# Rebalancing SBUF between the weight-staging pool and the large operand pool, with two small helper tiles folded into existing storage

A Trainium2 kernel in Tile, reviewed for correctness before it was run.

## The reference

~~~python
import math
import jax, jax.numpy as jnp
from jax import lax
import numpy as np
D_MODEL = 2048
BATCH = 1
SEQ = 256
DEPTH = 2
HEAD_DIM = 128
ROPE_THETA = 10000.0
NORM_EPS = 1e-6
D_FF = 4 * D_MODEL
N_MIX_HEADS = D_MODEL // HEAD_DIM
MOBA_HEADS = N_MIX_HEADS // 2
MOBA_BLOCK = 256
MOBA_TOPK = 3
SWA_HEADS = N_MIX_HEADS - MOBA_HEADS
SWA_KV_HEADS = 2
SWA_WINDOW = 128
FOX_HEADS = N_MIX_HEADS // 2
FOX_Q_BLOCK = 128
NSA_HEADS = N_MIX_HEADS - FOX_HEADS
NSA_KV_HEADS = 2
NSA_CMP_LEN = 32
NSA_CMP_STRIDE = 16
NSA_SLC_BLOCK = 64
NSA_SLC_TOPK = 16
NSA_WINDOW = 512
BAND_BLOCK = 128
Q_CHUNK = 64
NEG_INF = -1e30
N_EVEN = (DEPTH + 1) // 2
N_ODD = DEPTH // 2
EVEN_WIDTHS = (MOBA_HEADS * HEAD_DIM,) * 3 + (SWA_HEADS * HEAD_DIM, SWA_KV_HEADS * HEAD_DIM, SWA_KV_HEADS * HEAD_DIM)
ODD_WIDTHS = ((FOX_HEADS * HEAD_DIM,) * 3 + (FOX_HEADS, NSA_HEADS * HEAD_DIM)
              + (NSA_KV_HEADS * HEAD_DIM,) * 6 + (NSA_HEADS * 3,))
EVEN_IN = sum(EVEN_WIDTHS)
ODD_IN = sum(ODD_WIDTHS)
MIX_OUT = N_MIX_HEADS * HEAD_DIM
kernel_name = 'hybrid_moba_swa_fox_nsa_trunk'
def rms_norm(x, g):
    xf = x.astype(jnp.float32)
    y = xf * lax.rsqrt(jnp.mean(xf * xf, axis=-1, keepdims=True) + NORM_EPS)
    return (y * g.astype(jnp.float32)).astype(x.dtype)
def rope_tables(seq, dim):
    inv = 1.0 / (ROPE_THETA ** (jnp.arange(0, dim, 2, dtype=jnp.float32) / dim))
    ang = jnp.arange(seq, dtype=jnp.float32)[:, None] * inv[None, :]
    return jnp.cos(ang), jnp.sin(ang)
def apply_rope(x, cos, sin):
    x1, x2 = jnp.split(x.astype(jnp.float32), 2, axis=-1)
    c = cos[None, :, None, :]
    s = sin[None, :, None, :]
    return jnp.concatenate([x1 * c - x2 * s, x1 * s + x2 * c], axis=-1).astype(x.dtype)
def masked_softmax(s, mask):
    s = jnp.where(mask, s, NEG_INF)
    m = jnp.max(s, axis=-1, keepdims=True)
    p = jnp.where(mask, jnp.exp(s - m), 0.0)
    return p / jnp.maximum(jnp.sum(p, axis=-1, keepdims=True), 1e-30)
def split_cols(a, widths):
    cuts = [int(v) for v in np.cumsum(widths)[:-1]]
    return jnp.split(a, cuts, axis=-1)
def heads(a, n):
    return a.reshape(a.shape[0], a.shape[1], n, HEAD_DIM)
def banded_attention(q, k, v, window, sinks):
    B, S, Hq, hd = q.shape
    Hkv = k.shape[2]
    G = Hq // Hkv
    nb = S // BAND_BLOCK
    n_prev = -(-(window - 1) // BAND_BLOCK)
    pad = n_prev * BAND_BLOCK
    def band(a):
        ap = jnp.pad(a, ((0, 0), (pad, 0), (0, 0), (0, 0))).reshape(B, nb + n_prev, BAND_BLOCK, Hkv, hd)
        return jnp.concatenate([ap[:, i:i + nb] for i in range(n_prev + 1)], axis=2)
    kb, vb = band(k), band(v)
    qb = q.reshape(B, nb, BAND_BLOCK, Hkv, G, hd)
    s = jnp.einsum('bnqhgd,bnkhd->bnhgqk', qb, kb, preferred_element_type=jnp.float32) * (hd ** -0.5)
    t = jnp.arange(nb)[:, None] * BAND_BLOCK + jnp.arange(BAND_BLOCK)[None, :]
    spos = (jnp.arange(nb)[:, None] - n_prev) * BAND_BLOCK + jnp.arange((n_prev + 1) * BAND_BLOCK)[None, :]
    mask = (spos[:, None, :] <= t[:, :, None]) & (spos[:, None, :] > t[:, :, None] - window) & (spos[:, None, :] >= 0)
    mask = mask[None, :, None, None]
    s = jnp.where(mask, s, NEG_INF)
    m = jnp.max(s, axis=-1, keepdims=True)
    if sinks is not None:
        sk = sinks.astype(jnp.float32).reshape(1, 1, Hkv, G, 1, 1)
        m = jnp.maximum(m, sk)
    p = jnp.where(mask, jnp.exp(s - m), 0.0)
    den = jnp.sum(p, axis=-1, keepdims=True)
    if sinks is not None:
        den = den + jnp.exp(sk - m)
    p = p / den
    o = jnp.einsum('bnhgqk,bnkhd->bnqhgd', p.astype(v.dtype), vb)
    return o.reshape(B, S, Hq, hd)
def moba_attention(q, k, v):
    B, S, H, hd = q.shape
    nb = -(-S // MOBA_BLOCK)
    sp = nb * MOBA_BLOCK
    kpad = jnp.pad(k, ((0, 0), (0, sp - S), (0, 0), (0, 0)))
    vpad = jnp.pad(v, ((0, 0), (0, sp - S), (0, 0), (0, 0)))
    kbt = kpad.reshape(B, nb, MOBA_BLOCK, H, hd).transpose(0, 3, 1, 2, 4)
    vbt = vpad.reshape(B, nb, MOBA_BLOCK, H, hd).transpose(0, 3, 1, 2, 4)
    kmean = jnp.mean(kbt.astype(jnp.float32), axis=3)
    topk = min(MOBA_TOPK, nb)
    scale = hd ** -0.5
    n_chunks = S // Q_CHUNK
    qc = q.reshape(B, n_chunks, Q_CHUNK, H, hd).transpose(1, 0, 2, 3, 4)
    bi = jnp.arange(B)[:, None, None, None]
    hi = jnp.arange(H)[None, None, :, None]
    blk = jnp.arange(nb)
    def step(args):
        ci, qi = args
        t = ci * Q_CHUNK + jnp.arange(Q_CHUNK)
        own = (ci * Q_CHUNK) // MOBA_BLOCK
        gate = jnp.einsum('bqhd,bhnd->bqhn', qi.astype(jnp.float32), kmean)
        gate = jnp.where(blk < own, gate, NEG_INF)
        _, idx = lax.top_k(gate, topk)
        valid = idx < own
        ks = kbt[bi, hi, idx]
        vs = vbt[bi, hi, idx]
        s_sel = jnp.einsum('bqhd,bqhnkd->bqhnk', qi, ks, preferred_element_type=jnp.float32) * scale
        s_sel = jnp.where(valid[..., None], s_sel, NEG_INF).reshape(B, Q_CHUNK, H, topk * MOBA_BLOCK)
        ko = lax.dynamic_slice_in_dim(kpad, own * MOBA_BLOCK, MOBA_BLOCK, axis=1)
        vo = lax.dynamic_slice_in_dim(vpad, own * MOBA_BLOCK, MOBA_BLOCK, axis=1)
        s_own = jnp.einsum('bqhd,bkhd->bqhk', qi, ko, preferred_element_type=jnp.float32) * scale
        kpos = own * MOBA_BLOCK + jnp.arange(MOBA_BLOCK)
        s_own = jnp.where((kpos[None, :] <= t[:, None])[None, :, None, :], s_own, NEG_INF)
        p = jax.nn.softmax(jnp.concatenate([s_sel, s_own], axis=-1), axis=-1)
        p_sel = p[..., :topk * MOBA_BLOCK].reshape(B, Q_CHUNK, H, topk, MOBA_BLOCK).astype(v.dtype)
        p_own = p[..., topk * MOBA_BLOCK:].astype(v.dtype)
        return jnp.einsum('bqhnk,bqhnkd->bqhd', p_sel, vs) + jnp.einsum('bqhk,bkhd->bqhd', p_own, vo)
    o = lax.map(step, (jnp.arange(n_chunks), qc))
    return o.transpose(1, 0, 2, 3, 4).reshape(B, S, H, hd)
def forgetting_attention(q, k, v, log_f):
    B, S, H, hd = q.shape
    scale = hd ** -0.5
    cum = jnp.cumsum(log_f, axis=1).transpose(0, 2, 1)
    n_blk = S // FOX_Q_BLOCK
    qb = q.reshape(B, n_blk, FOX_Q_BLOCK, H, hd).transpose(1, 0, 2, 3, 4)
    kpos = jnp.arange(S)
    def step(args):
        bi, qi = args
        t = bi * FOX_Q_BLOCK + jnp.arange(FOX_Q_BLOCK)
        cq = lax.dynamic_slice_in_dim(cum, bi * FOX_Q_BLOCK, FOX_Q_BLOCK, axis=2)
        s = jnp.einsum('bqhd,bkhd->bhqk', qi, k, preferred_element_type=jnp.float32) * scale
        s = s + cq[..., :, None] - cum[..., None, :]
        p = masked_softmax(s, kpos[None, :] <= t[:, None])
        return jnp.einsum('bhqk,bkhd->bqhd', p.astype(v.dtype), v)
    o = lax.map(step, (jnp.arange(n_blk), qb))
    return o.transpose(1, 0, 2, 3, 4).reshape(B, S, H, hd)
def nsa_compress(a, pos, w1, w2):
    B, S, H, hd = a.shape
    n_cmp = (S - NSA_CMP_LEN) // NSA_CMP_STRIDE + 1
    idx = jnp.arange(n_cmp)[:, None] * NSA_CMP_STRIDE + jnp.arange(NSA_CMP_LEN)[None, :]
    blocks = a[:, idx] + pos[:, None, :]
    flat = blocks.transpose(0, 1, 3, 2, 4).reshape(B, n_cmp, H, NSA_CMP_LEN * hd)
    return jax.nn.gelu(flat @ w1) @ w2
def nsa_compressed_selected(q, k_cmp, v_cmp, k_slc, v_slc):
    B, S, Hq, hd = q.shape
    Hkv = k_slc.shape[2]
    G = Hq // Hkv
    n_cmp = k_cmp.shape[1]
    n_slc = S // NSA_SLC_BLOCK
    topk = min(NSA_SLC_TOPK, n_slc)
    scale = hd ** -0.5
    cmp_end = jnp.arange(n_cmp) * NSA_CMP_STRIDE + NSA_CMP_LEN - 1
    c_start = jnp.arange(n_cmp)[:, None] * NSA_CMP_STRIDE
    s_start = jnp.arange(n_slc)[None, :] * NSA_SLC_BLOCK
    overlap = ((c_start < s_start + NSA_SLC_BLOCK) & (c_start + NSA_CMP_LEN > s_start)).astype(jnp.float32)
    ksb = k_slc.reshape(B, n_slc, NSA_SLC_BLOCK, Hkv, hd).transpose(0, 3, 1, 2, 4)
    vsb = v_slc.reshape(B, n_slc, NSA_SLC_BLOCK, Hkv, hd).transpose(0, 3, 1, 2, 4)
    bi = jnp.arange(B)[:, None, None, None]
    hi = jnp.arange(Hkv)[None, :, None, None]
    blk = jnp.arange(n_slc)
    n_chunks = S // Q_CHUNK
    qc = q.reshape(B, n_chunks, Q_CHUNK, Hkv, G, hd).transpose(1, 0, 2, 3, 4, 5)
    def step(args):
        ci, qi = args
        t = ci * Q_CHUNK + jnp.arange(Q_CHUNK)
        s_c = jnp.einsum('bqhgd,bnhd->bhgqn', qi, k_cmp, preferred_element_type=jnp.float32) * scale
        p_c = masked_softmax(s_c, cmp_end[None, :] <= t[:, None])
        o_c = jnp.einsum('bhgqn,bnhd->bqhgd', p_c.astype(v_cmp.dtype), v_cmp)
        imp = jnp.einsum('bhgqn,nj->bhqj', p_c, overlap)
        cur = (t // NSA_SLC_BLOCK)[:, None]
        forced = (blk == 0) | (blk == cur) | (blk == cur - 1)
        imp = jnp.where(forced, jnp.inf, imp)
        imp = jnp.where(blk > cur, -jnp.inf, imp)
        _, sel = lax.top_k(imp, topk)
        ks = ksb[bi, hi, sel]
        vs = vsb[bi, hi, sel]
        s_s = jnp.einsum('bqhgd,bhqnkd->bhgqnk', qi, ks, preferred_element_type=jnp.float32) * scale
        kpos = sel[..., None] * NSA_SLC_BLOCK + jnp.arange(NSA_SLC_BLOCK)
        m_s = (kpos <= t[:, None, None])[:, :, None]
        p_s = masked_softmax(s_s.reshape(B, Hkv, G, Q_CHUNK, topk * NSA_SLC_BLOCK),
                             m_s.reshape(B, Hkv, 1, Q_CHUNK, topk * NSA_SLC_BLOCK)).reshape(s_s.shape)
        o_s = jnp.einsum('bhgqnk,bhqnkd->bqhgd', p_s.astype(vs.dtype), vs)
        return o_c, o_s
    o_c, o_s = lax.map(step, (jnp.arange(n_chunks), qc))
    back = lambda o: o.transpose(1, 0, 2, 3, 4, 5).reshape(B, S, Hq, hd)
    return back(o_c), back(o_s)
def even_mixer(h, w_in, sinks, w_out, cos, sin):
    B, S, _ = h.shape
    qa, ka, va, qb, kb, vb = split_cols(h @ w_in, EVEN_WIDTHS)
    qa = apply_rope(heads(qa, MOBA_HEADS), cos, sin)
    ka = apply_rope(heads(ka, MOBA_HEADS), cos, sin)
    qb = apply_rope(heads(qb, SWA_HEADS), cos, sin)
    kb = apply_rope(heads(kb, SWA_KV_HEADS), cos, sin)
    oa = moba_attention(qa, ka, heads(va, MOBA_HEADS))
    ob = banded_attention(qb, kb, heads(vb, SWA_KV_HEADS), SWA_WINDOW, sinks)
    o = jnp.concatenate([oa.reshape(B, S, -1), ob.reshape(B, S, -1)], axis=-1)
    return o @ w_out
def odd_mixer(h, w_in, forget_b, k_pos, k_w1, k_w2, v_pos, v_w1, v_w2, w_out, cos, sin):
    B, S, _ = h.shape
    qc, kc, vc, fc, qd, kcmp, vcmp, kslc, vslc, kwin, vwin, gd = split_cols(h @ w_in, ODD_WIDTHS)
    log_f = jax.nn.log_sigmoid(fc.astype(jnp.float32) + forget_b.astype(jnp.float32))
    oc = forgetting_attention(heads(qc, FOX_HEADS), heads(kc, FOX_HEADS), heads(vc, FOX_HEADS), log_f)
    qd = apply_rope(heads(qd, NSA_HEADS), cos, sin)
    k_c = nsa_compress(apply_rope(heads(kcmp, NSA_KV_HEADS), cos, sin), k_pos, k_w1, k_w2)
    v_c = nsa_compress(heads(vcmp, NSA_KV_HEADS), v_pos, v_w1, v_w2)
    o_cmp, o_slc = nsa_compressed_selected(qd, k_c, v_c,
                                           apply_rope(heads(kslc, NSA_KV_HEADS), cos, sin),
                                           heads(vslc, NSA_KV_HEADS))
    o_win = banded_attention(qd, apply_rope(heads(kwin, NSA_KV_HEADS), cos, sin),
                             heads(vwin, NSA_KV_HEADS), NSA_WINDOW, None)
    g = jax.nn.sigmoid(gd.reshape(B, S, NSA_HEADS, 3).astype(jnp.float32)).astype(qd.dtype)
    od = g[..., 0:1] * o_cmp + g[..., 1:2] * o_slc + g[..., 2:3] * o_win
    o = jnp.concatenate([oc.reshape(B, S, -1), od.reshape(B, S, -1)], axis=-1)
    return o @ w_out
def setup_inputs(seed: int = 0) -> dict:
    key = jax.random.key(seed)
    ks = jax.random.split(key, 21)
    nrm = lambda k, shape, scale: jax.random.normal(k, shape, jnp.float32) * scale
    L, hd = NSA_CMP_LEN, HEAD_DIM
    return {
        'x': nrm(ks[0], (BATCH, SEQ, D_MODEL), 1.0),
        'c': nrm(ks[1], (BATCH, D_MODEL), 1.0),
        'norm_mix_g': 1.0 + nrm(ks[2], (DEPTH, D_MODEL), 0.02),
        'norm_mlp_g': 1.0 + nrm(ks[3], (DEPTH, D_MODEL), 0.02),
        'ada_w': nrm(ks[4], (DEPTH, D_MODEL, 6 * D_MODEL), 0.5 * D_MODEL ** -0.5),
        'ada_b': nrm(ks[5], (DEPTH, 6 * D_MODEL), 0.02),
        'mlp_up': nrm(ks[6], (DEPTH, D_MODEL, D_FF), D_MODEL ** -0.5),
        'mlp_down': nrm(ks[7], (DEPTH, D_FF, D_MODEL), D_FF ** -0.5),
        'even_w_in': nrm(ks[8], (N_EVEN, D_MODEL, EVEN_IN), D_MODEL ** -0.5),
        'even_sinks': nrm(ks[9], (N_EVEN, SWA_HEADS), 0.5),
        'even_w_out': nrm(ks[10], (N_EVEN, MIX_OUT, D_MODEL), MIX_OUT ** -0.5),
        'odd_w_in': nrm(ks[11], (N_ODD, D_MODEL, ODD_IN), D_MODEL ** -0.5),
        'fox_forget_b': 3.0 + nrm(ks[12], (N_ODD, FOX_HEADS), 0.5),
        'nsa_k_pos': nrm(ks[13], (N_ODD, L, hd), 0.1),
        'nsa_k_w1': nrm(ks[14], (N_ODD, L * hd, hd), (L * hd) ** -0.5),
        'nsa_k_w2': nrm(ks[15], (N_ODD, hd, hd), hd ** -0.5),
        'nsa_v_pos': nrm(ks[16], (N_ODD, L, hd), 0.1),
        'nsa_v_w1': nrm(ks[17], (N_ODD, L * hd, hd), (L * hd) ** -0.5),
        'nsa_v_w2': nrm(ks[18], (N_ODD, hd, hd), hd ** -0.5),
        'odd_w_out': nrm(ks[19], (N_ODD, MIX_OUT, D_MODEL), MIX_OUT ** -0.5),
        'final_norm_g': 1.0 + nrm(ks[20], (D_MODEL,), 0.02),
    }
def reference(x, c, norm_mix_g, norm_mlp_g, ada_w, ada_b, mlp_up, mlp_down, even_w_in, even_sinks,
              even_w_out, odd_w_in, fox_forget_b, nsa_k_pos, nsa_k_w1, nsa_k_w2, nsa_v_pos, nsa_v_w1,
              nsa_v_w2, odd_w_out, final_norm_g):
    S = x.shape[1]
    cos, sin = rope_tables(S, HEAD_DIM)
    cond = jax.nn.silu(c)
    for i in range(DEPTH):
        mod = cond @ ada_w[i] + ada_b[i]
        sh1, sc1, g1, sh2, sc2, g2 = [m[:, None, :] for m in jnp.split(mod, 6, axis=-1)]
        h = rms_norm(x, norm_mix_g[i]) * (1.0 + sc1) + sh1
        if i % 2 == 0:
            j = i // 2
            y = even_mixer(h, even_w_in[j], even_sinks[j], even_w_out[j], cos, sin)
        else:
            j = i // 2
            y = odd_mixer(h, odd_w_in[j], fox_forget_b[j], nsa_k_pos[j], nsa_k_w1[j], nsa_k_w2[j],
                          nsa_v_pos[j], nsa_v_w1[j], nsa_v_w2[j], odd_w_out[j], cos, sin)
        x = x + g1 * y
        h = rms_norm(x, norm_mlp_g[i]) * (1.0 + sc2) + sh2
        x = x + g2 * (jnp.square(jax.nn.relu(h @ mlp_up[i])) @ mlp_down[i])
    return rms_norm(x, final_norm_g)
_drawn_inputs = setup_inputs
def setup_inputs(seed=0):
    import zlib
    import numpy as np
    out = dict(_drawn_inputs(seed))
    spreads = {}
    factors = {'norm_mix_g': 8.0,
     'norm_mlp_g': 4.517,
     'even_sinks': 8.0,
     'fox_forget_b': 4.374,
     'nsa_k_pos': 26.855,
     'nsa_k_w1': 4.583,
     'nsa_k_w2': 4.388,
     'nsa_v_pos': 61.896,
     'final_norm_g': 8.14}
    for name, (base, spread) in spreads.items():
        noise = np.random.default_rng([zlib.crc32(name.encode()), seed]).standard_normal(out[name].shape)
        drawn = base * np.exp(spread * noise) if base else spread * noise
        out[name] = __import__('jax').numpy.asarray(drawn.astype(out[name].dtype))
    for name, factor in factors.items():
        out[name] = (out[name] * factor).astype(out[name].dtype)
    return out
~~~

## The kernel before

This version passed the check below.

Parts that the change does not touch are left out, as marked.

~~~python
import math
from collections import deque
from contextlib import ExitStack, nullcontext
import numpy as np
import concourse.bacc as _bacc
import concourse.bass as bass
import concourse.tile as tile
from concourse import mybir
from concourse import mybir as _mybir
from concourse.bass_utils import run_bass_kernel_spmd
F32 = mybir.dt.float32
F32R = mybir.dt.float32r
AF = mybir.ActivationFunctionType
ALU = mybir.AluOpType
AX = mybir.AxisListType
PSUM = bass.MemoryType.PSUM
D = 2048
S = 256
KT = D // 128
HD = 128
DFF = 4 * D
SCALE = HD ** -0.5
EPS = 1e-6
NEG = -1e30
C_COS, C_SX, C_MASK, C_CMP, C_RV, C_TRI, C_ID = 0, 256, 512, 1152, 1182, 1183, 1567
C_SEL = 1695
C_TOT = 1727
C_PAD = 1760
THREE, WIDE, SWAPPED = (16, 48), (0, 0), (48, 48)
KS = 2
K2C = 2
NBIG = 32
NW = 4
NS = 8
K1_GROUPS = ((0, 2), (2, 2), (4, 4), (8, 4), (12, 4))
K1_T = (True, True, False, False, False)
R_K1 = (0.6, 0.75, 0.9, 0.9, 1.6)
R_OUT = 1.0
R_K2 = 0.9
R_M0 = 0.6
R_ODD = 0.2
R_ODD2 = 1.0
R_M1 = 2.2
GATE = True
NORM_A = True
def _constants():
    c = np.zeros((128, C_TOT), np.float32)
    inv = (np.float32(1.0) / (np.float32(10000.0) ** (np.arange(0, HD, 2, dtype=np.float32) / np.float32(HD)))).astype(np.float32)
    ang = (np.arange(S, dtype=np.float32)[:, None] * inv[None, :]).astype(np.float32)
    cos, sin = np.cos(ang).T.astype(np.float32), np.sin(ang).T.astype(np.float32)
    c[:64, C_COS:C_COS + S] = cos
    c[64:, C_COS:C_COS + S] = cos
    c[:64, C_SX:C_SX + S] = -sin
    c[64:, C_SX:C_SX + S] = sin
    i = np.arange(128)
    tri = np.where(i[None, :] <= i[:, None], 0.0, NEG).astype(np.float32)
    band = np.where(i[None, :] > i[:, None], 0.0, NEG).astype(np.float32)
    c[:, C_MASK:C_MASK + 128] = tri
    c[:, C_MASK + 256:C_MASK + 384] = tri
    c[:, C_MASK + 384:C_MASK + 512] = band
    c[:, C_MASK + 512:C_MASK + 640] = tri
    n = np.arange(15)
    for qt in range(2):
        ok = (16 * n[None, :] + 31) <= (qt * 128 + i)[:, None]
        c[:, C_CMP + 15 * qt:C_CMP + 15 * qt + 15] = np.where(ok, 0.0, NEG)
    c[:, C_RV] = (i >= 31)
    up = (i[:, None] <= i[None, :]).astype(np.float32)
    c[:, C_TRI:C_TRI + 128] = up
    c[:, C_TRI + 128:C_TRI + 256] = 1.0
    c[:, C_TRI + 256:C_TRI + 384] = up
    c[:, C_ID:C_ID + 128] = np.eye(128, dtype=np.float32)
    c[:, C_SEL:C_SEL + 32] = np.tile(np.eye(32, dtype=np.float32), (4, 1))
    return c
def build(tc, consts, x, c, norm_mix_g, norm_mlp_g, ada_w, ada_b, mlp_up, mlp_down, even_w_in, even_sinks,
          even_w_out, odd_w_in, fox_forget_b, nsa_k_pos, nsa_k_w1, nsa_k_w2, nsa_v_pos, nsa_v_w1,
          nsa_v_w2, odd_w_out, final_norm_g, out):
    nc = tc.nc
    V, A, T, G, SP = nc.vector, nc.scalar, nc.tensor, nc.gpsimd, nc.sync
    ctx = ExitStack()
    with ctx:
        def pool(name, **kw):
            return ctx.enter_context(tc.tile_pool(name=name, **kw))
        opnd = pool("opnd", bufs=1)
        wst = pool("wst", bufs=NS)
        whp = pool("whp", bufs=NW)
        wlp = pool("wlp", bufs=NW)
        big = pool("big", bufs=NBIG)
        const = pool("const", bufs=1)
        att = pool("att", bufs=1)
        wrk = pool("wrk", bufs=2)
        tmp = pool("tmp", bufs=4)
        sml = pool("sml", bufs=4)
        psm = pool("psm", bufs=4, space=PSUM)
        psa = pool("psa", bufs=2, space=PSUM)
        psx = pool("psx", bufs=1, space=PSUM)
        cst = opnd.tile([128, C_PAD], F32, name="cst")
        cos, sx = cst[:, C_COS:C_COS + S], cst[:, C_SX:C_SX + S]
        mask = cst[:, C_MASK:C_MASK + 640]
        ident = cst[:, C_ID:C_ID + 128]
        ones = cst[:, C_TRI + 128:C_TRI + 256]
        xT = opnd.tile([128, KT, S], F32, name="xT")
        xs = opnd.tile([128, KT, 2 * S], F32R, name="xs")
        colA = const.tile([128, 80], F32, name="colA")
        adab = const.tile([128, 192], F32, name="adab")
        mod = const.tile([128, 12, KT], F32, name="mod")
        cond = const.tile([128, KT], F32, name="cond")
        sinkb = const.tile([128, 8], F32, name="sinkb")
        sacc = const.tile([128, S], F32, name="sacc")
        Rs = sacc
        def aux(shape=(128, 512)):
            return psx.tile(list(shape), F32, tag="aux", name="aux")
        def bank():
            return psa.tile([128, 512], F32, tag="bank", name="bank")
        def t256(shape=(128, S)):
            return tmp.tile(list(shape), F32, tag="t", name="t")
        def pair():
            return tmp.tile([128, 2, S], F32, tag="t2", name="t2", bufs=2)
        def u_tile():
            return big.tile([128, 2, S], F32, tag="b", name="u")
        def s32(shape=(128, 32)):
            return sml.tile(list(shape), F32, tag="s", name="s", bufs=5)
        last = []
        gate = {}
        power = const.tile([128, 2], F32, name="power")
        V.memset(power, -0.5)
        def square_add(kt, first):
            if first:
                A.activation(sacc, xT[:, kt, :], AF.Square)
            else:
                s = t256()
                i = A.activation(s, xT[:, kt, :], AF.Square)
                if kt >= KT - 2:
                    last.append(s)
                    gate.update(A=i.ins)
                else:
                    V.tensor_tensor(sacc, sacc, s, op=ALU.add)
        crow = big.tile([16, 128], F32, tag="b", name="crow")
        rows = big.tile([96, 3, 128], F32, tag="b", name="rows")
        A.dma_start(crow, c.rearrange("o (k p) -> (o k) p", p=128))
        SP.dma_start(cst[:, C_ID:C_TOT], consts[:, C_ID:C_TOT])
        A.dma_start(rows[0:32, 0, :], norm_mix_g.rearrange("l (k p) -> (l k) p", p=128))
        A.dma_start(rows[32:64, 0, :], norm_mlp_g.rearrange("l (k p) -> (l k) p", p=128))
        A.dma_start(rows[64:80, 0, :], final_norm_g.rearrange("(k p) -> k p", p=128))
        for l in range(2):
            A.dma_start(rows[:, 1 + l, :], ada_b[l].rearrange("(k p) -> k p", p=128))
        xtok = [[wst.tile([128, 1024], F32, tag="w", name="xtok") for _ in range(2)] for _ in range(2)]
        for q in range(2):
            for j in range(2):
                SP.dma_start(xtok[q][j], x[0, 128 * j:128 * j + 128, 1024 * q:1024 * q + 1024])
        ps = aux()
        T.transpose(ps[:, 0:16], crow, ident[0:16, 0:16])
        th = s32()
        A.activation(th[:, 0:KT], ps[:, 0:16], AF.Tanh, scale=0.5)
        V.tensor_scalar(th[:, 0:KT], th[:, 0:KT], 1.0, 0.5, op0=ALU.add, op1=ALU.mult)
        V.tensor_tensor(cond, th[:, 0:KT], ps[:, 0:16], op=ALU.mult)
        ssq = s32()
        for q in range(2):
            for j in range(2):
                junk = wrk.tile([128, 1024], F32, tag="acc", name="junk")
                A.activation(junk, xtok[q][j], AF.Square, accum_out=ssq[:, 2 * j + q:2 * j + q + 1])
            for h in range(4):
                ps = psm.tile([128, 2, S], F32, tag="mm", name="xps")
                k0 = 8 * q + 2 * h
                for kk in range(2):
                    for j in range(2):
                        T.transpose(ps[:, kk, 128 * j:128 * j + 128], xtok[q][j][:, 128 * (2 * h + kk):128 * (2 * h + kk) + 128], ident)
                V.tensor_copy(xT[:, k0:k0 + 2, :], ps)
        ss0 = s32()
        V.tensor_reduce(ss0[:, 0:2], ssq[:, 0:4].rearrange("p (j q) -> p j q", q=2), AX.X, ALU.add)
        def late_vectors():
            ps = aux()
            T.transpose(ps[:, 0:80], rows[0:80, 0, :], ident[0:80, 0:80])
            V.tensor_copy(colA, ps[:, 0:80])
            for l in range(2):
                ps = aux()
                T.transpose(ps[:, 0:96], rows[:, 1 + l, :], ident[0:96, 0:96])
                V.tensor_copy(adab[:, 96 * l:96 * l + 96], ps[:, 0:96])
        fb = const.tile([128, 8], F32, name="fb")
        def tables():
            SP.dma_start(cst[:, 0:C_ID], consts[:, 0:C_ID])
        def later_vectors():
            srow = att.tile([1, 8], F32, tag="srow", name="srow")
            SP.dma_start(srow, even_sinks)
            frow = att.tile([1, 8], F32, tag="frow", name="frow")
            SP.dma_start(frow, fox_forget_b)
            return srow, frow
        unit = const.tile([1, 128], F32, name="unit")
        V.memset(unit, 1.0)
        def sinks(srow, frow):
            for row, dst in ((srow, sinkb), (frow, fb)):
                ps = aux()
                T.matmul(ps[:, 0:8], unit, row, start=True, stop=True)
                V.tensor_copy(dst, ps[:, 0:8])
        def after(e):
            return tc.issue_after(gate[e]) if e in gate else nullcontext()
        def ada(l, secs, c0, cw, tensor):
            cols = cw * len(secs)
            split = len(secs) == 2 and cw == 256
            kn = KS * 512 // (cw if split else cols)
            if tensor:
                row = psx.tile([128, 512], F32, tag="row", name="row")
            else:
                acc = wrk.tile([128, 1024], F32, tag="acc", name="acc")[:, 0:cols]
            pairs = []
            for t in range(KT // kn):
                src = ada_w[l, 128 * kn * t:128 * kn * (t + 1), :].rearrange("(k p) (s n) -> p k s n", p=128, n=D)
                for z, s in enumerate(secs if split else secs[0:1]):
                    w = wst.tile([128, kn, cw if split else cols], F32, tag="w", name="wa")
                    if kn == 1:
                        SP.dma_start(w[:, 0, :].rearrange("p (s n) -> p s n", n=cw), src[:, 0, secs[0]:secs[-1] + 1, c0:c0 + cw])
                    else:
                        SP.dma_start(w, src[:, :, s, c0:c0 + cw])
                    if l == 1:
                        def add(t=t, w=w):
                            with tc.issue_after(wl_last[0]):
                                if t == 0:
                                    V.tensor_scalar(acc, w[:, 0, :], cond[:, 0:1], None, op0=ALU.mult)
                                else:
                                    V.scalar_tensor_tensor(acc, w[:, 0, :], cond[:, t:t + 1], acc, op0=ALU.mult, op1=ALU.add)
                            if t == KT - 1:
                                columns(l, secs, c0, cw, tensor, acc)
                        behind.append(((l, secs[0]), add))
                        continue
                    if tensor and not split:
                        pairs.append((t, w))
                        if t % 2:
                            for tt, ww in pairs:
                                for i in range(kn):
                                    k = kn * tt + i
                                    q = 32 * (k % 4)
                                    T.matmul(row[q:q + 32, 0:cols], cond[:, k:k + 1].to_broadcast([128, 32]), ww[:, i, :],
                                             start=k < 4, stop=k >= KT - 4, tile_position=(0, q), skip_group_check=True)
                            pairs.clear()
                        continue
                    for i in range(kn):
                        k = kn * t + i
                        hold = after("V")
                        if tensor:
                            q, n = 32 * (k % 4), cw if split else cols
                            T.matmul(row[q:q + 32, n * z:n * z + n], cond[:, k:k + 1].to_broadcast([128, 32]), w[:, i, :],
                                     start=k < 4 and z == 0, stop=k >= KT - 4 and (not split or z == 1), tile_position=(0, q), skip_group_check=True)
                        elif k == 0:
                            with hold:
                                V.tensor_scalar(acc, w[:, i, :], cond[:, 0:1], None, op0=ALU.mult)
                        else:
                            with hold:
                                V.scalar_tensor_tensor(acc, w[:, i, :], cond[:, k:k + 1], acc, op0=ALU.mult, op1=ALU.add)
                if t == KT // kn - 1 and l == 0:
                    if tensor:
                        acc = wrk.tile([128, 1024], F32, tag="acc", name="acc")[:, 0:512]
                        A.activation(acc, row, AF.Copy)
                    columns(l, secs, c0, cw, tensor, acc)
                yield t == KT // kn - 1
        late = deque()
        behind = deque()
        wl_last = [None]
        def columns(l, secs, c0, cw, tensor, acc):
            red = s32()
            blocks = cw * len(secs) // 512
            def block(b):
                ps = psx.tile([128, 4, 128], F32, tag=("aux", "row")[b], name="cps")
                for i in range(4):
                    T.transpose(ps[:, i, :], acc[:, 512 * b + 128 * i:512 * b + 128 * i + 128], ident)
                src = ps.rearrange("p a (j q) -> p a j q", q=32)[:, :, :, 0] if tensor else ps
                V.tensor_reduce(red[:, 4 * b:4 * b + 4], src, AX.X, ALU.add)
                if b < blocks - 1:
                    return
                k0, n = c0 // 128, cw // 128
                for z, s in enumerate(secs):
                    m = mod[:, 6 * l + s, k0:k0 + n]
                    a0 = 96 * l + 16 * s + k0
                    V.tensor_tensor(m, red[:, n * z:n * z + n], adab[:, a0:a0 + n], op=ALU.add)
                    if s in (1, 4):
                        g0 = (0 if s == 1 else 32) + 16 * l + k0
                        V.scalar_tensor_tensor(m, m, 1.0, colA[:, g0:g0 + n], op0=ALU.add, op1=ALU.mult)
            for b in range(blocks):
                late.append(((l, secs[0]), lambda b=b: block(b)))
        fill = deque()
        credit = [0.0]
        rate = [0.0]
        def queue(l, secs, tensor, c0, cw):
            fill.append(((l, secs[0]), ada(l, secs, c0, cw, tensor)))
        closed = [(0, 2)]
        def pump():
            while fill and fill[0][0] not in closed:
                if next(fill[0][1]):
                    fill.popleft()
                return
        def tick():
            if late:
                late.popleft()[1]()
            for _ in range(len(behind)):
                behind.popleft()[1]()
            credit[0] += 2 * rate[0]
            while credit[0] >= 1.0:
                credit[0] -= 1.0
                pump()
        def need(left, *keys):
            while sum(k in keys for k, _ in fill) > left:
                pump()
            while any(k in keys for k, _ in behind):
                behind.popleft()[1]()
            while any(k in keys for k, _ in late):
                late.popleft()[1]()
        def part(pool, tag, at):
            t = pool.tile([128, KS * 512 + 64], F32R, tag=tag, name=tag)
            return t[:, at:at + KS * 512].rearrange("p (k n) -> p k n", k=KS)
        def load(W, r0, kn, c0, ncol, place=THREE):
            parts = []
            for g in range(0, kn, KS):
                w = wst.tile([128, KS, ncol], F32, tag="w", name="w")
# ... lines 312 to 320 left out
        def mm_tile():
            return psm.tile([128, 512], F32, tag="mm", name="mm")
# ... lines 323 to 432 left out
        def hs_tile():
            return big.tile([128, 2 * S], F32R, tag="b", name="hs")
        def st32():
            return att.tile([128, 32], F32, tag="st", name="st", bufs=4)
# ... lines 437 to 441 left out
        def sumsq():
# ... lines 443 to 445 left out
            for t in parts:
                for j in range(2):
                    T.matmul(ps[:, j:j + 1], t[:, 128 * j:128 * j + 128], ones[:, 0:1], start=t is sacc and j == 0, stop=t is parts[-1] and j == 1, skip_group_check=True)
            return ps[:, 0:2]
        def keep(R):
            A.activation(Rs, R, AF.Copy)
        def norm_scale(ms):
            r = rstd(ms)
            R = aux()
# ... lines 455 to 498 left out
        def down(W, row0, tiles, order, ev, lazy=None, sums=True, mid=None, ahead=None):
            for blk in range(4):
                P = [mm_tile() for _ in range(4)]
# ... lines 502 to 563 left out
        def p_tile():
            return att.tile([128, 416], F32, tag="p", name="p", bufs=3)
        def scores(q, k, k0=0):
            sc = bank()
            T.matmul(sc[:, 0:128], q[:, 0:128], k[:, k0:k0 + 128], start=True, stop=True)
            T.matmul(sc[:, 128:384], q[:, 128:256], k[:, k0:k0 + 256], start=True, stop=True)
            return sc
        def smax(p, sc, m, segs):
            for i, (o, n, mk, scl, init) in enumerate(segs):
                V.tensor_tensor_reduce(p[:, o:o + n], sc[:, o:o + n], mk, scl, init, ALU.add, ALU.max, m[:, i:i + 1])
        def spexp(p, m, den, segs):
            for i, (o, n) in enumerate(segs):
                A.activation(p[:, o:o + n], p[:, o:o + n], AF.Exp, bias=m[:, i:i + 1], accum_out=den[:, i:i + 1])
        def pT(p, pt):
            for b in range(3):
                T.transpose(pt[:, 128 * b:128 * b + 128], p[:, 128 * b:128 * b + 128], ident)
            s = att.tile([128, 384], F32, tag="pt", name="pt", bufs=2)
            A.activation(s, pt[:, 0:384], AF.Copy)
            return s
        def causal_head(h, q, k, v, mk0, mk1, scl=SCALE, sink=None):
            sc = scores(q, k)
            p, st = p_tile(), st32()
            init = NEG if sink is None else sink
            smax(p, sc, st, [(0, 128, mk0, scl, init), (128, 256, mk1, scl, init)])
            V.tensor_scalar(st[:, 2:4], st[:, 0:2], -1.0, None, op0=ALU.mult)
            spexp(p, st[:, 2:4], st[:, 4:6], [(0, 128), (128, 256)])
            if sink is not None:
                for i in range(2):
                    A.activation(st[:, 8 + i:9 + i], sink, AF.Exp, bias=st[:, 2 + i:3 + i])
                V.tensor_tensor(st[:, 4:6], st[:, 4:6], st[:, 8:10], op=ALU.add)
            V.reciprocal(st[:, 6:8], st[:, 4:6])
            V.tensor_scalar(p[:, 0:128], p[:, 0:128], st[:, 6:7], None, op0=ALU.mult)
            if NORM_A:
                A.activation(p[:, 128:384], p[:, 128:384], AF.Copy, scale=st[:, 7:8])
            else:
                V.tensor_scalar(p[:, 128:384], p[:, 128:384], st[:, 7:8], None, op0=ALU.mult)
            pt = pT(p, sc)
            o = sc
            T.matmul(o[:, 0:256], v[0], pt[:, 0:256], start=True, stop=False)
            T.matmul(o[:, 128:256], v[1], pt[:, 256:384], start=False, stop=True)
            split_to(h, o[:, 0:256])
        def copy_v(dst):
            def ev(j, P):
                n = dst.shape[2]
                A.activation(dst[:, j, :], P[:, 0:n], AF.Copy)
            return ev
        def even():
            W = even_w_in[0]
            o = [None] * 16
            kb, vb = u_tile(), u_tile()
            qb = [[u_tile() for _ in range(2)] for _ in range(2)]
            qa, ka, va = [], [], []
            for b in range(2):
                for z in (qa, ka, va):
                    z.append([u_tile() for _ in range(2)])
            def swa(b):
                for i in range(4):
                    h = 4 * b + i
                    v = [vb[:, j, 128 * b:128 * b + 128] for j in range(2)]
                    o[8 + h] = hs_tile()
                    causal_head(o[8 + h], qb[b][i // 2][:, i % 2, :], kb[:, b, :], v, mask[:, 0:128], mask[:, 384:640],
                                           sink=sinkb[:, h:h + 1])
            def moba(b):
                for i in range(4):
                    v = [va[b][j].rearrange("p a c -> p (a c)")[:, 128 * i:128 * i + 128] for j in range(2)]
                    o[4 * b + i] = hs_tile()
                    causal_head(o[4 * b + i], qa[b][i // 2][:, i % 2, :], ka[b][i // 2][:, i % 2, :], v,
                                               mask[:, 0:128], mask[:, 128:384])
            held = [bank() for _ in range(2)]
            end = len(K1_GROUPS) - 1
            def features(g):
                need(end - g, (0, 0))
                k0, kn = K1_GROUPS[g]
                return make_h(0, 0, 1, Rs, range(k0, k0 + kn))
            for g, (k0, kn) in enumerate(K1_GROUPS):
                features(g)
                rate[0] = R_K1[g]
                if g == end - 1:
                    srow = later_vectors()
                if g == end:
                    closed.clear()
                    tables()
                kproj(W, g, 4096, [(0, "T", kb), (256, "V2", vb)], k0, kn, held, g == end)
                if g == end:
                    rope(kb, kb)
                for b in range(2):
                    kproj(W, g, 3072 + 512 * b, [(256 * i, "T", qb[b][i]) for i in range(2)], k0, kn)
                    if g == end - 1 and b == 0:
                        sinks(*srow)
                    if g == end:
                        for i in range(2):
                            rope(qb[b][i], qb[b][i])
                        swa(b)
                for b in range(2):
                    kproj(W, g, 512 * b, [(256 * i, "T", qa[b][i]) for i in range(2)], k0, kn)
                    kproj(W, g, 1024 + 512 * b, [(256 * i, "T", ka[b][i]) for i in range(2)], k0, kn)
                    if g == end:
                        for i in range(2):
                            rope(qa[b][i], qa[b][i])
                            rope(ka[b][i], ka[b][i])
                    kproj(W, g, 2048 + 512 * b, [(0, j, va[b][j]) for j in range(2)], k0, kn)
                    if g == end:
                        moba(b)
            return o
        def up_streamed(l, R):
            us = [u_tile() for _ in range(8 * K2C)]
            for g in range(4):
                need(3 - g, (l, 3))
                ia, iv = spread_h(l, 3, 4, R, g)
                for b in range(4 * K2C):
                    if g == 0 and b == 1 and GATE:
                        gate.update(A=ia.ins, V=iv.ins)
                    kproj(mlp_up[l], g, 512 * b, [(256 * i, "T", us[2 * b + i]) for i in range(2)], fresh=g == 0 and b == 0)
                gate.clear()
            return us
        def compress_in(a, pos):
            prow = att.tile([32, 128], F32, tag="prow", name="prow")
            SP.dma_start(prow, pos)
            ps = aux()
            T.transpose(ps[:, 0:32], prow, ident[0:32, 0:32])
            pc = s32()
            V.tensor_copy(pc, ps[:, 0:32])
            av = a.rearrange("p h (b l) -> p l h b", l=16)
            X = [u_tile().rearrange("p a c -> p (a c)").rearrange("p (l m) -> p l m", m=32) for _ in range(2)]
            for half in range(2):
                V.memset(X[half][:, :, 30:32], 0.0)
                V.tensor_tensor(X[half][:, :, 0:30].rearrange("p l (h n) -> p l h n", n=15), av[:, :, :, half:half + 15],
                                pc[:, 16 * half:16 * half + 16].unsqueeze(2).unsqueeze(3).to_broadcast([128, 16, 2, 15]), op=ALU.add)
            return X
        def compress(X, w1, w2):
            w2s = att.tile([128, 128], F32, tag="w2", name="w2", bufs=2)
            SP.dma_start(w2s, w2)
            y = bank()
            for half in range(2):
                ws = []
                for z in range(2):
                    ws.append(wst.tile([128, 8, 128], F32, tag="w", name="w1"))
                    r0 = 2048 * half + 1024 * z
                    SP.dma_start(ws[z], w1[r0:r0 + 1024, :].rearrange("(l p) m -> p l m", p=128))
                for l in range(16):
                    j, ll = l % 4, 16 * half + l
                    T.matmul(y[32 * j:32 * j + 32, 0:128], X[half][:, l, :], ws[l // 8][:, l % 8, :], start=ll < 4, stop=ll >= 28, tile_position=(0, 32 * j))
            return y, w2s
        def gelu_sum(y):
            ys = t256()
            V.tensor_copy(ys[:, 0:128], y[:, 0:128])
            ps = aux()
            T.matmul(ps[:, 0:32], ys[:, 0:128], cst[:, C_SEL:C_SEL + 32], start=True, stop=True)
            z, q = s32(), s32()
            V.tensor_copy(z, ps[:, 0:32])
            V.tensor_tensor(q, z, z, op=ALU.mult)
            V.tensor_scalar(q, q, 0.044715, 1.0, op0=ALU.mult, op1=ALU.add)
            V.tensor_tensor(q, q, z, op=ALU.mult)
            A.activation(q, q, AF.Tanh, scale=math.sqrt(2.0 / math.pi))
            V.scalar_tensor_tensor(q, q, 1.0, z, op0=ALU.add, op1=ALU.mult)
            gt = att.tile([128, 32], F32, tag="gt", name="gt", bufs=2)
            V.tensor_scalar(gt, q, 0.5, None, op0=ALU.mult)
            return gt
        def odd():
            W = odd_w_in[0]
            o = [None] * 16
            tri = cst[:, C_TRI:C_TRI + 384]
            kc, vc, vs, vw, kw = [u_tile() for _ in range(5)]
            kx = att.tile([128, 2, 15 + S], F32, tag="kx", name="kx")
            def to_pair(dst):
                return lambda mt, P: evict(P, dst[mt // 2][:, mt % 2, :])
            proj(W, 4104, [("T", 512, to_pair([kc, vc]))])
            rope(kc, kc)
            ft = const.tile([128, 2, 32], F32, name="ft")
            gate = const.tile([128, 2, 24], F32, name="gate")
            lf = const.tile([128, 2, 8], F32, name="lf")
            cum = const.tile([128, 2, 8], F32, name="cum")
            ncum = const.tile([128, 2, 8], F32, name="ncum")
            def window_and_gates():
                Pk = [mm_tile() for _ in range(2)]
                Pv = [mm_tile() for _ in range(2)]
                for g in range(4):
                    w = wst.tile([128, 4, 256], F32, tag="w", name="w")
                    SP.dma_start(w, W[512 * g:512 * g + 512, 5128:5384].rearrange("(k p) n -> p k n", p=128))
                    wh, wl = [q.rearrange("p k n -> p (k n)").rearrange("p (k n) -> p k n", n=256) for q in (part(whp, "wh", THREE[0]), part(wlp, "wl", THREE[1]))]
                    A.activation(wh, w, AF.Copy)
                    V.tensor_tensor(wl, w, wh.bitcast(F32), op=ALU.subtract)
                    tick()
                    for mt in range(2):
                        mm_T(Pk[mt], [(wh[:, k, :], wl[:, k, :]) for k in range(4)], 128 * mt, 128, xs_rhs(4 * g), g == 0, g == 3)
                        if g == 3:
                            evict(Pk[mt], kw[:, mt, :])
                    ws = []
                    for h in range(2):
                        r0 = 512 * g + 256 * h
                        w = wst.tile([128, 2, 288], F32, tag="w", name="wg")
                        SP.dma_start(w[:, :, 0:280], W[r0:r0 + 256, 5384:5664].rearrange("(k p) n -> p k n", p=128))
                        SP.dma_start(w[:, :, 280:288], W[r0:r0 + 256, 3072:3080].rearrange("(k p) n -> p k n", p=128))
                        wh, wl = [q.rearrange("p k n -> p (k n)")[:, 0:640].rearrange("p (k n) -> p k n", n=320)[:, :, 0:288]
                                  for q in (part(whp, "wh", SWAPPED[0]), part(wlp, "wl", SWAPPED[1]))]
                        A.activation(wh, w, AF.Copy)
                        V.tensor_tensor(wl, w, wh.bitcast(F32), op=ALU.subtract)
                        ws.extend((wh[:, k, :], wl[:, k, :]) for k in range(2))
                    mm_V(Pv, ws, 0, 288, 4 * g, g == 0, g == 3)
                    if g == 3:
                        for j in range(2):
                            A.activation(ft[:, j, :], Pv[j][:, 256:288], AF.Copy)
                            A.activation(vw[:, j, :], Pv[j][:, 0:256], AF.Copy)
            def gates():
                A.activation(gate, ft[:, :, 0:24], AF.Tanh, scale=0.5)
                V.tensor_scalar(gate, gate, 1.0, 0.5, op0=ALU.add, op1=ALU.mult)
                la, lz = const.tile([128, 2, 8], F32, name="la"), const.tile([128, 2, 8], F32, name="lz")
                lq = const.tile([128, 2, 8], F32, name="lq")
                z = ft[:, :, 24:32]
                V.tensor_tensor(z, z, fb.unsqueeze(1).to_broadcast([128, 2, 8]), op=ALU.add)
                A.activation(la, z, AF.Abs)
                A.activation(la, la, AF.Exp, scale=-1.0)
                V.tensor_scalar(lz, la, 2.0, None, op0=ALU.add)
                V.reciprocal(lz, lz)
                V.tensor_tensor(lz, lz, la, op=ALU.mult)
                V.tensor_tensor(la, lz, lz, op=ALU.mult)
                V.tensor_scalar(lq, la, 1.0 / 17, 1.0 / 15, op0=ALU.mult, op1=ALU.add)
                for n in (13, 11, 9, 7, 5, 3, 1):
                    V.tensor_tensor(lq, lq, la, op=ALU.mult)
                    V.tensor_scalar(lq, lq, 1.0 / n, None, op0=ALU.add)
                V.scalar_tensor_tensor(lz, lz, 2.0, lq, op0=ALU.mult, op1=ALU.mult)
                V.scalar_tensor_tensor(lf, z, 0.0, lz, op0=ALU.min, op1=ALU.subtract)
            def cumulate():
                ps = aux()
                T.matmul(ps[:, 0:8], tri[:, 0:128], lf[:, 0, :], start=True, stop=True)
                T.matmul(ps[:, 8:16], tri[:, 128:256], lf[:, 0, :], start=True, stop=False)
                T.matmul(ps[:, 8:16], tri[:, 256:384], lf[:, 1, :], start=False, stop=True)
                V.tensor_copy(cum, ps[:, 0:16].rearrange("p (j h) -> p j h", h=8))
                V.tensor_scalar(ncum, cum, -1.0, None, op0=ALU.mult)
# ... lines 793 to 810 left out
            vcm = const.tile([15, 2, 128], F32, name="vcm")
# ... lines 812 to 821 left out
            def nsa_head(hh, q, h):
# ... lines 823 to 842 left out
                for i, s in enumerate(segb):
                    V.tensor_scalar(pb[:, s[0]:s[0] + s[1]], pb[:, s[0]:s[0] + s[1]], st[:, 28 + i:29 + i], None, op0=ALU.mult)
                pt, ov = sa, sa
                for b, o0 in enumerate((15, 158, 286)):
                    T.transpose(pt[:, 128 * b:128 * b + 128], pa[:, o0:o0 + 128], ident)
                T.transpose(pt[0:15, 384:512], pa[:, 0:15], ident)
                for b in range(3):
                    T.transpose(sb[:, 128 * b:128 * b + 128], pb[:, 128 * b:128 * b + 128], ident)
                T.transpose(sb[0:15, 384:512], pa[:, 143:158], ident)
                pas, pbs = [att.tile([128, 384], F32, tag="pt", name="pt", bufs=2) for _ in range(2)]
                pcs = att.tile([15, 256], F32, tag="pc", name="pc")
                A.activation(pas, pt[:, 0:384], AF.Copy)
                A.activation(pcs[:, 0:128], pt[0:15, 384:512], AF.Copy)
                A.activation(pbs, sb[:, 0:384], AF.Copy)
                A.activation(pcs[:, 128:256], sb[0:15, 384:512], AF.Copy)
# ... lines 858 to 866 left out
            def fox_bias(h):
# ... lines 868 to 870 left out
                mh = att.tile([128, 384], F32, tag="mh", name="mh", bufs=1)
# ... lines 872 to 907 left out
        R = norm_scale(sumsq())
# ... lines 909 to 927 left out
_INS = ["x", "c", "norm_mix_g", "norm_mlp_g", "ada_w", "ada_b", "mlp_up", "mlp_down", "even_w_in", "even_sinks",
        "even_w_out", "odd_w_in", "fox_forget_b", "nsa_k_pos", "nsa_k_w1", "nsa_k_w2", "nsa_v_pos", "nsa_v_w1",
        "nsa_v_w2", "odd_w_out", "final_norm_g"]
_OUTS = [((1, S, D), "float32")]
def kernel(**inputs):
# ... lines 933 to 937 left out
    for name, a in arrays.items():
        args.append(nc.dram_tensor(name, a.shape, _mybir.dt.from_np(a.dtype), kind="ExternalInput").ap())
    for i, (shape, dt) in enumerate(_OUTS):
        args.append(nc.dram_tensor(f"out_{i}_dram", shape, _mybir.dt.from_np(np.dtype(dt)), kind="ExternalOutput").ap())
# ... lines 942 to 946 left out
~~~

## The change

The change deepens the weight-staging pool from eight to nine 4 KiB slots, so that more weight DMAs can be in flight. To pay for it, the large operand pool drops from 32 to 31 slots of 2 KiB. Two small tiles also lose storage of their own. The row of ones that broadcasts the sinks and forget biases comes from the constant table already in SBUF, and the NSA position rows borrow a slot of the `pt` tag.

~~~diff
--- before.py
+++ after.py
@@ -28,11 +28,11 @@
 C_PAD = 1760
 THREE, WIDE, SWAPPED = (16, 48), (0, 0), (48, 48)
 KS = 2
 K2C = 2
-NBIG = 32
+NBIG = 31
 NW = 4
-NS = 8
+NS = 9
 K1_GROUPS = ((0, 2), (2, 2), (4, 4), (8, 4), (12, 4))
 K1_T = (True, True, False, False, False)
 R_K1 = (0.6, 0.75, 0.9, 0.9, 1.6)
 R_OUT = 1.0
@@ -183,14 +183,12 @@
             SP.dma_start(srow, even_sinks)
             frow = att.tile([1, 8], F32, tag="frow", name="frow")
             SP.dma_start(frow, fox_forget_b)
             return srow, frow
-        unit = const.tile([1, 128], F32, name="unit")
-        V.memset(unit, 1.0)
         def sinks(srow, frow):
             for row, dst in ((srow, sinkb), (frow, fb)):
                 ps = aux()
-                T.matmul(ps[:, 0:8], unit, row, start=True, stop=True)
+                T.matmul(ps[:, 0:8], ones[0:1, :], row, start=True, stop=True)
                 V.tensor_copy(dst, ps[:, 0:8])
         def after(e):
             return tc.issue_after(gate[e]) if e in gate else nullcontext()
         def ada(l, secs, c0, cw, tensor):
@@ -676,9 +674,9 @@
                     kproj(mlp_up[l], g, 512 * b, [(256 * i, "T", us[2 * b + i]) for i in range(2)], fresh=g == 0 and b == 0)
                 gate.clear()
             return us
         def compress_in(a, pos):
-            prow = att.tile([32, 128], F32, tag="prow", name="prow")
+            prow = att.tile([128, 384], F32, tag="pt", name="pt", bufs=2)[0:32, 0:128]
             SP.dma_start(prow, pos)
             ps = aux()
             T.transpose(ps[:, 0:32], prow, ident[0:32, 0:32])
             pc = s32()
~~~

## The check

The check is the build for the chip, then a run in the instruction-level simulator with its race detector on. The run must end, and the outputs must be finite and agree with the reference within bounds. The ways it can end:

A. it passes
B. a data race: two accesses to the same memory (SBUF, PSUM or DRAM) that nothing orders, a PSUM bank conflict among them
C. a semaphore race: a wait that different increments can meet, or an increment or clear that is not ordered with a wait and can change what the wait sees
D. deadlock or hang: instructions wait on each other for ever, whether the build finds the cycle, the simulator stops, or the run times out
E. NaN or inf turns up in an output or on the way
F. wrong values: finite, but they differ from the reference by more than the check allows
G. a read of memory that was never written or still holds another tile's data, or an access out of bounds
H. the build refuses the kernel: no space, an operand or instruction that the hardware rules do not allow, or a check of the builder such as low-precision accumulation
I. the chip stops the program with an error

## The review, before the run

**Source of the ones (least trusted).** `sinks` broadcasts two [1, 8] rows with a K=1 matmul. Its stationary operand was `unit`, which `V.memset(unit, 1.0)` filled at the start. It is now `ones[0:1, :]`, where `ones = cst[:, C_TRI + 128:C_TRI + 256]`, that is columns 1311 to 1438 of `cst`.

`cst` is loaded in two pieces. The startup DMA is `SP.dma_start(cst[:, C_ID:C_TOT], ...)`, columns 1567 to 1726: the identity and the selector. Columns 0 to 1566, which hold the ones, arrive only through `tables()`, which issues `SP.dma_start(cst[:, 0:C_ID], ...)`.

Walking `even()` with `end = 4`:
- At g = 3, `srow = later_vectors()` runs.
- Still at g = 3, after the b = 0 `kproj`, `sinks(*srow)` issues both matmuls.
- At g = 4, `closed.clear()` and then `tables()` run.

The read of columns 1311 to 1438 therefore precedes their first write in program order. Tile records a write-after-read edge, so the table DMA waits for the matmul, and no reordering can rescue the read.

Other readers of the late columns shown are safe. `rope`, the masks and `tri` come after `tables()`. The visible reader of `ones` is `sumsq`; the first norm takes its sums from `ss0` through `accum_out`. No visible line writes these columns earlier.

`opnd` is the first pool opened and `cst` is the only tile of its tag, so no earlier tile left values there. The bytes are the simulator's NaN fill. If the read is not stopped at once, NaN × row fills `ps[:, 0:8]`, then `sinkb` and `fb`. From there it reaches every SWA softmax through `sink=sinkb[:, h:h + 1]`, and the log-forget path. The fault is the unwritten read; NaN is its symptom.

**SBUF space.** The delta is +4096 (wst) − 2048 (big) − 512 (`unit`) − 512 (`prow`) = +1024 bytes per partition. Visible tiles total about 226,912 bytes before and 227,936 after. The Trainium skill's SBUF page gives 224 KiB active per partition, which is 229,376. The visible total already exceeds what remains after the usual 16 KiB scratch, so the elided setup must relax that reserve. At most about 1.4 KiB is left for elided tiles and for what remains of that reserve: tight, but plausible.

**big at 31 slots.** `even()` opens 18 `u_tile`s and adds 16 `hs` tiles gradually. `qb[0]` is free after `swa(0)`, and `kb`, `vb` and `qb[1]` after `swa(1)`. The live count stays near 24. `up_streamed` holds 16 tiles. The MLP conversion to `hs` tiles and `down` are elided, so a set of exactly 32 live tiles cannot be excluded. That is a modest deadlock risk.

**prow in `pt`.** The tile is [128, 384] with `bufs=2`, sliced `[0:32, 0:128]`. The DMA writes exactly that slice and `T.transpose(ps[:, 0:32], prow, ident[0:32, 0:32])` reads exactly it. Tile orders the DMA after the previous `pt` readers. `nsa_head` needs both slots together, but `compress_in` keeps none after its transpose. Safe.

**NS = 9.** Each `wst` tile is at most 1024 fp32 values, so each slot is 4096 bytes. A ninth slot only relaxes waiting. Safe.

**Shapes and dtypes.** `ones[0:1, :]` is [1, 128] fp32 starting at partition 0, like `srow` and `frow`. The 8-column output fits one bank, with `start=True, stop=True`. Legal.

**Races and semaphores.** No manual semaphore is added, Tile generates every wait, and `aux` use is unchanged. Nothing new here.

**Numerics.** Once loaded, the table holds exactly 1.0, so the values would match `unit`. Timing is the only problem.

Chances: A 4, B 1, C 1, D 6, E 30, F 2, G 48, H 7, I 1.

Forecast: G.

## The result

The version read memory that it had not written, or went out of bounds.

~~~text
RuntimeError: Attempt to read data for sbuf tensor cst_94 (id: 6) accessed memory that's uninitialized
~~~

## The repair

A later version passed the same check. Against the failing version:

~~~diff
--- before.py
+++ after.py
@@ -181,19 +181,19 @@
         def later_vectors():
             srow = att.tile([1, 8], F32, tag="srow", name="srow")
             SP.dma_start(srow, even_sinks)
             frow = att.tile([1, 8], F32, tag="frow", name="frow")
             SP.dma_start(frow, fox_forget_b)
             return srow, frow
         def sinks(srow, frow):
             for row, dst in ((srow, sinkb), (frow, fb)):
                 ps = aux()
-                T.matmul(ps[:, 0:8], ones[0:1, :], row, start=True, stop=True)
+                T.matmul(ps[:, 0:8], ident[0:1, 0:1].to_broadcast([1, 128]), row, start=True, stop=True)
                 V.tensor_copy(dst, ps[:, 0:8])
         def after(e):
             return tc.issue_after(gate[e]) if e in gate else nullcontext()
         def ada(l, secs, c0, cw, tensor):
             cols = cw * len(secs)
             split = len(secs) == 2 and cw == 256
             kn = KS * 512 // (cw if split else cols)
             if tensor:
                 row = psx.tile([128, 512], F32, tag="row", name="row")
~~~

## Why

The fault is the new stationary operand in `sinks`: `T.matmul(ps[:, 0:8], ones[0:1, :], row, start=True, stop=True)`. It reads columns of the constant table that no instruction has written by that point.

`ones` is `cst[:, C_TRI + 128:C_TRI + 256]`. With `C_TRI` equal to 1183, that is columns 1311 to 1438. The table `cst` is filled in two parts:

- At startup, `SP.dma_start(cst[:, C_ID:C_TOT], consts[:, C_ID:C_TOT])` writes columns 1567 to 1726, the identity and the selector.
- Later, `tables()` issues `SP.dma_start(cst[:, 0:C_ID], consts[:, 0:C_ID])`, which writes columns 0 to 1566. The ones lie in this part.

`K1_GROUPS` has five entries, so `end` is 4. In `even()` the trips run as follows:

- At g = 3, `later_vectors()` issues the two row DMAs.
- In the same trip, after the `kproj` of b = 0 in the first loop over b, `sinks(*srow)` issues its matmuls.
- At g = 4, `tables()` issues the DMA that would have written the ones.

The read thus stands one trip ahead of the write. Tile derives dependencies from the order in which the code issues accesses. It therefore sees a read followed by a write and makes the DMA wait for the matmul. It cannot pull the table load forward to serve the read.

`opnd` is the first pool opened and `cst` is the only tile of its tag, so the columns hold only the simulator's fill. The simulator stops on "Attempt to read data for sbuf tensor cst_94 (id: 6) accessed memory that's uninitialized". The message names the table, not the instruction.

Before the change, the same matmul read `unit`, its own tile, written by `V.memset(unit, 1.0)` before `sinks` was ever called. That memset was the write the change removed without a replacement.

The repair changes one operand, to `ident[0:1, 0:1].to_broadcast([1, 128])`. `ident` starts at `C_ID`, inside the startup DMA, so Tile orders the matmul after a DMA that already stands before it. The element read is row 0, column 0 of `np.eye(128)`, which is 1.0, and the broadcast repeats it 128 times. The product is the one `unit` gave. This cures the fault, because the matmul now reads written data of the right value.

The repaired version passed with everything else in place. The other parts of the change therefore have nothing to do with the failure: `NBIG = 31`, `NS = 9`, and the position rows kept in a slot of the `pt` tag. The repaired run also shows that the build finds space for them and that they cause no deadlock.

The evidence does not say which of the two matmuls in `sinks` raised the error. The one on `srow` stands first in code order. Moving `tables()` ahead of `sinks` should also supply the ones, at the price of an earlier load; that is not run.

## On a chip

By the code it can do harm: the table load comes after the read and Tile holds it back, so the matmul would multiply the sinks and forget biases by whatever partition 0 held in columns 1311 to 1438, with nothing shown that would stop it. Nothing shown says what SBUF holds before its first write, so the result is right where those columns already hold 1.0, and nothing shown ensures that they do.

## The review in hindsight

The review was right, and it named the line and the mechanism. The deciding step was to split `cst` by its two DMAs, place `ones` at columns 1311 to 1438, and walk `even()` with `end = 4`: `sinks(*srow)` at g = 3, `tables()` at g = 4. The remark that "Tile records a write-after-read edge" closed the escape that scheduling might rescue the read.

Its call that the "fault is the unwritten read; NaN is its symptom" also held, since the tool stopped at the read of `cst_94`.

It still gave E a 30. The simulator was expected to fill unwritten memory with NaN, so the symptom was plausible.

The suspicions about space and about 31 slots were kept small, and the repaired run with the same pools closes both. The figure of "near 24" live tiles was an estimate rather than a full count.

## What to carry to other kernels

When a private constant tile is replaced by a slice of a shared table, check which DMA writes that slice, column by column, and where it is issued relative to each reader. When a table is loaded in parts, a reader can count on the parts whose loads stand before it in the code, not on the rest. Tile orders conflicting accesses as the code lists them, so a read listed before its write stays before it. If an early part of the table holds the needed value, as the identity's 1.0 did here, a broadcast of that element may serve, as it did in the repaired run.
